# A change to a kernel

A Trainium2 kernel in raw Bass. Each change is traced through the code before it is run; then its result is given, and at the end why.

## The inputs

From the reference program:

~~~python
D_MODEL = 1024
BATCH = 1
SEQ = 256
DEPTH = 2
HEAD_DIM = 64
SB_HEADS = D_MODEL // 256
SB_WIDTH = SB_HEADS * HEAD_DIM
CV_WIDTH = D_MODEL // 4
CV_KERNEL = 31
DL_HEADS = D_MODEL // 128
DL_WIDTH = DL_HEADS * HEAD_DIM
MIX_WIDTH = SB_WIDTH + CV_WIDTH + DL_WIDTH
IN_WIDTH = 3 * SB_WIDTH + 2 * CV_WIDTH + 3 * DL_WIDTH
DL_PATTERN = ((128, 1), (512, 4), (2048, 16))
BLOCK = 128
ROPE_THETA = 10000.0
N_MEM = 256
X_HEADS = 4
X_HEAD_DIM = D_MODEL // X_HEADS
D_FF = 2816
FFN_KERNEL = 3
EPS = 1e-6
kernel_name = 'hybrid_stickbreak_conformer_dilated'
_drawn_inputs = setup_inputs
def setup_inputs(seed: int = 0) -> dict:
    key = jax.random.key(seed)
    ks = jax.random.split(key, 32)
    f32 = jnp.float32
    def dense(k, shape, fan_in):
        return jax.random.normal(k, shape, f32) * (fan_in ** -0.5)
    def gain(k, shape):
        return 1.0 + 0.02 * jax.random.normal(k, shape, f32)
    def bias(k, shape):
        return 0.02 * jax.random.normal(k, shape, f32)
    offset = jax.random.randint(ks[2], (BATCH, 1), 0, 1024, dtype=jnp.int32)
    positions = (offset + jnp.arange(SEQ, dtype=jnp.int32)[None, :]).astype(jnp.int32)
    return {
        'x': jax.random.normal(ks[0], (BATCH, SEQ, D_MODEL), f32),
        'mem': jax.random.normal(ks[1], (BATCH, N_MEM, D_MODEL), f32),
        'positions': positions,
        'mix_norm_pre': gain(ks[3], (DEPTH, D_MODEL)),
        'w_in': dense(ks[4], (DEPTH, D_MODEL, IN_WIDTH), D_MODEL),
        'cv_w': dense(ks[5], (DEPTH, CV_KERNEL, CV_WIDTH), CV_KERNEL),
        'cv_b': bias(ks[6], (DEPTH, CV_WIDTH)),
        'cv_ln_g': gain(ks[7], (DEPTH, CV_WIDTH)),
        'cv_ln_b': bias(ks[8], (DEPTH, CV_WIDTH)),
        'cv_pw_w': dense(ks[9], (DEPTH, CV_WIDTH, CV_WIDTH), CV_WIDTH),
        'cv_pw_b': bias(ks[10], (DEPTH, CV_WIDTH)),
        'w_out': dense(ks[11], (DEPTH, MIX_WIDTH, D_MODEL), MIX_WIDTH),
        'mix_norm_post': gain(ks[12], (DEPTH, D_MODEL)),
        'x_norm_pre': gain(ks[13], (DEPTH, D_MODEL)),
        'mem_norm': gain(ks[14], (DEPTH, D_MODEL)),
        'x_wq': dense(ks[15], (DEPTH, D_MODEL, D_MODEL), D_MODEL),
        'x_wk': dense(ks[16], (DEPTH, D_MODEL, D_MODEL), D_MODEL),
        'x_wv': dense(ks[17], (DEPTH, D_MODEL, D_MODEL), D_MODEL),
        'x_wo': dense(ks[18], (DEPTH, D_MODEL, D_MODEL), D_MODEL),
        'x_norm_post': gain(ks[19], (DEPTH, D_MODEL)),
        'ffn_norm_pre': gain(ks[20], (DEPTH, D_MODEL)),
        'ffn_w_up': dense(ks[21], (DEPTH, D_MODEL, 2 * D_FF), D_MODEL),
        'ffn_conv_w': dense(ks[22], (DEPTH, FFN_KERNEL, 2 * D_FF), FFN_KERNEL),
        'ffn_conv_b': bias(ks[23], (DEPTH, 2 * D_FF)),
        'ffn_w_down': dense(ks[24], (DEPTH, D_FF, D_MODEL), D_FF),
        'ffn_norm_post': gain(ks[25], (DEPTH, D_MODEL)),
    }
def setup_inputs(seed=0):
    import zlib
    import numpy as np
    out = dict(_drawn_inputs(seed))
    spreads = {}
    factors = {'cv_ln_g': 3.689,
     'cv_ln_b': 4.655,
     'mix_norm_post': 2.884,
     'x_norm_pre': 3.329,
     'x_norm_post': 3.29,
     'ffn_norm_pre': 2.988,
     'ffn_conv_b': 2.858,
     'ffn_norm_post': 4.114,
     'cv_pw_b': 2.975}
    for name, (base, spread) in spreads.items():
        noise = np.random.default_rng([zlib.crc32(name.encode()), seed]).standard_normal(out[name].shape)
        drawn = base * np.exp(spread * noise) if base else spread * noise
        out[name] = jnp.asarray(drawn.astype(out[name].dtype))
    for name, factor in factors.items():
        out[name] = (out[name] * factor).astype(out[name].dtype)
    return out
~~~

## The kernel

This version passes the check below. Parts that the changes do not touch are left out, as marked.

~~~python
from contextlib import ExitStack
import numpy as np
import concourse.bass as bass
from concourse import mybir
F32 = mybir.dt.float32
F32R = mybir.dt.float32r
BF16 = mybir.dt.bfloat16
I32 = mybir.dt.int32
ACT = mybir.ActivationFunctionType
ALU = mybir.AluOpType
AX_X = mybir.AxisListType.X
P = 128
# ... lines 13 to 15 left out
TOK = SEQ // P
# ... lines 17 to 25 left out
NT = 512
HALF = HD // 2
UNITS = 2
GW = UNITS * NT
# ... lines 30 to 33 left out
G_IN = G_WK0 + PER_TILE
G_DLQ, G_CV, G_DLK, G_DLV, G_SBQK, G_SBV = (G_IN + i * PER_TILE for i in range(6))
# ... lines 36 to 43 left out
GROUPS = G_DOWN + 2 * DOWN_GROUPS
RING = 4
AHEAD = RING - 1
# ... lines 47 to 79 left out
        self.engine, self.sem, self.n = engine, sem, 0
# ... lines 81 to 87 left out
    def __init__(self, sem, per_layer, before=0, unit=1):
        self.sem, self.per_layer, self.before, self.unit = sem, per_layer, before, unit
    def at(self, layer, n):
        return (layer * self.per_layer + (self.before + n)) * self.unit
def hybrid_trunk(nc, x, mem, pos, consts, gains, params, pw, stream, out):
    with ExitStack() as ctx:
        def sb(name, cols, dt=F32):
            return ctx.enter_context(nc.sbuf_tensor(name, [P, cols], dt))
        def signal(name, per_layer, before=0, unit=1):
            return Signal(ctx.enter_context(nc.semaphore(name)), per_layer, before, unit)
# ... lines 98 to 106 left out
        held_hi = nc.alloc_sbuf_tensor_at("held_hi", [P, HELD * GW], F32R, offset=base + held_at)
        held_lo = nc.alloc_sbuf_tensor_at("held_lo", [P, HELD * GW], F32R, offset=base + held_at + HELD * GW * 4)
        assert held_at + 2 * HELD * GW * 4 <= ARENA * 4
        raw = sb("raw", RING * GW)
        whi = sb("whi", RING * GW, F32R)
        wlo = sb("wlo", RING * GW, F32R)
# ... lines 113 to 175 left out
        xpT_at = held_at + 2 * HELD * GW * 4
        assert xpT_at + 2 * SEQ * 4 <= ARENA * 4
        xpT_lo = nc.alloc_sbuf_tensor_at("xpT_lo", [P, 2 * SEQ], F32R, offset=base + xpT_at)
        def home(g):
            hi, lo = (held_hi, held_lo) if held(g) else (whi, wlo)
            s = slice(g % RING * GW, (g % RING + 1) * GW)
            return hi[:, s], lo[:, s]
# ... lines 183 to 187 left out
        psA = ctx.enter_context(nc.psum_tensor("psAB", [P, 2, NT], F32))
        psAB = [psA[:, 0], psA[:, 1]]
# ... lines 190 to 201 left out
        attended = accs[1][1][:, 0:SEQ]
# ... lines 203 to 209 left out
        first_at = lambda t, b: TOK * b + t + 1
# ... lines 211 to 219 left out
        mult = cst[:, CC_MUL:CC_MUL + AW]
        raw_in = [signal(f"raw_in{s}", GROUPS // RING, unit=16) for s in range(RING)]
        w_hi = signal("w_hi", GROUPS)
        w_lo = signal("w_lo", GROUPS)
        w_used = signal("w_used", GROUPS, before=RING)
        mem0_in = signal("mem0_in", 0, before=1, unit=16)
        mem1_in = signal("mem1_in", 0, before=1, unit=16)
        head_in = signal("head_in", 0, before=1, unit=16)
        cst_in = signal("cst_in", 0, before=1, unit=16)
        x_in = [[signal(f"x{t}_in{n}", 0, before=1, unit=16) for n in range(2)] for t in range(TOK)]
        pos_in = signal("pos_in", 0, before=1, unit=16)
        trig_arg = signal("trig_arg", 0, before=1)
        trig_ready = signal("trig_ready", 0, before=1)
        gain0_in = signal("gain0_in", 0, before=1, unit=16)
        gain0_tr = signal("gain0_tr", 0, before=1)
        gain0_cols = signal("gain0_cols", 0, before=1)
        root_spread = signal("root_spread", 0, before=1)
# ... lines 237 to 242 stand in the diff
        mem_gains_tr = signal("mem_gains_tr", 0, before=1)
        gpost_in = signal("gpost_in", 3, before=1, unit=16)
        par_in = signal("par_in", 2, before=2, unit=16)
        idle_set = signal("idle_set", 0, before=1)
        mem_sq = signal("mem_sq", 0, before=TOK)
        mem_ms = signal("mem_ms", 0, before=TOK)
        mem_rs = signal("mem_rs", 0, before=TOK)
        mg_done = signal("mg_done", 0, before=TOK)
        mt_tr = signal("mt_tr", 0, before=2 * TOK)
        mt_base = signal("mt_base", 0, before=2 * TOK)
        mem_cols_in = signal("mem_cols_in", 0, before=1)
        mt_hi = signal("mt_hi", 2, before=2)
        mt_lo = signal("mt_lo", 2, before=2)
# ... lines 256 to 261 left out
        xt_hi = signal("xt_hi", 3 * 2 * TOK)
        xt_lo = signal("xt_lo", 3 * 2 * TOK)
# ... lines 264 to 287 left out
        dlv_in = signal("dlv_in", TOK)
# ... lines 289 to 369 left out
        def _(sp_):
            def group(g):
                slot = g % RING
                sp_.dma_start(raw[:, slot * GW:(slot + 1) * GW], stream[load_order(g)]).then_inc(raw_in[slot].sem, 16)
# ... lines 374 to 386 left out
            for g in range(RING, DEPTH * GROUPS):
                sp_.wait_ge(w_lo.sem, g + 1 - RING)
# ... lines 389 to 460 left out
        def _(act):
            own = Chain(act, act_chain)
            def memory_base(t):
                for b in range(2):
                    act.wait_ge(mt_tr.sem, 2 * t + b + 1)
                    act.activation(memn[:, t * D + b * NT:t * D + (b + 1) * NT], psCD[b], ACT.Copy).then_inc(mt_base.sem, 1)
            def memory_hi(layer, b):
                act.wait_ge(mem_cols_in.sem, 1)
                act.wait_ge(mt_base.sem, 2 * TOK)
                for c in range(4 * b, 4 * b + 4):
                    e = act.activation(mem_part(mT_hi, c), mem_chunk(c), ACT.Copy, scale=mem_gain(layer, c))
                e.then_inc(mt_hi.sem, 1)
            def split_group(l, g):
                s = g % RING
                act.wait_ge(raw_in[s].sem, raw_in[s].at(l, g // RING + 1))
                act.wait_ge(w_used.sem, w_used.at(l, used_before(g)))
                act.activation(home(g)[0], raw[:, s * GW:(s + 1) * GW], ACT.Copy).then_inc(w_hi.sem, 1)
# ... lines 478 to 490 left out
                act.activation(junk[:, t * D:(t + 1) * D], memn[:, t * D:(t + 1) * D], ACT.Square,
                               accum_out=st(S_YSQ + t)).then_inc(mem_sq.sem, 1)
            def first_input_hi(t, b, n=4):
                act.wait_ge(gain0_cols.sem, 1)
                act.wait_ge(x0_tr.sem, 1)
                if t or b:
                    act.wait_ge(xt_tr.sem, first_at(t, b))
                for c in range(n):
                    e = act.activation(x_chunks(0, b, t)[:, c], first_block(t, b, c), ACT.Copy,
                                       scale=gain0[:, 4 * b + c:4 * b + c + 1])
                e.then_inc(xt_hi.sem, 1)
            act.dma_start(cst[:, 0:CC_TRI], consts[:, 0:CC_TRI]).then_inc(head_in.sem, 16)
            act.dma_start(gain_rows, gains[0, MIX_PRE, :].rearrange("(k p) -> k p", p=P)).then_inc(gain0_in.sem, 16)
# ... lines 504 to 510 stand in the diff
            first_input_hi(1, 1)
            split_group(0, 2)
            split_group(0, 3)
            for l in range(DEPTH):
                split_to = [RING]
                def split(upto):
                    upto = min(upto, GROUPS * (DEPTH - l) - 1)
                    for g in range(split_to[0], upto + 1):
                        split_group(l, g)
                    split_to[0] = max(split_to[0], upto + 1)
                def square_y(t, n, bank_set):
                    act.activation(junk[:, t * D + n * NT:t * D + (n + 1) * NT], y_banks[bank_set][t],
                                   ACT.Square, accum_out=st(S_YSQ + 2 * t + n)).then_inc(y_sq.sem, 1)
# ... lines 524 to 563 left out
                def input_hi(i, t):
                    for b in range(2):
                        act.wait_ge(xt_tr.sem, xt_tr.at(l, 2 * TOK * i + 2 * t + b + 1))
                        act.activation(x_chunks(0, b, t), blocks(psCD[b]), ACT.Copy).then_inc(xt_hi.sem, 1)
                def transposed_in(dst, src, g_end, arrived):
                    act.wait_ge(w_used.sem, w_used.at(l, g_end))
                    for b in range(2):
                        act.activation(dst[:, b * 2 * SEQ:(b + 1) * 2 * SEQ], src[b], ACT.Copy).then_inc(arrived.sem, 1)
                def v_rows(n, src, g_end):
                    act.wait_ge(w_used.sem, w_used.at(l, g_end))
                    for t in range(TOK):
                        act.activation(V[:, t * D + n * NT:t * D + (n + 1) * NT], src[t], ACT.Copy).then_inc(V_in.sem, 1)
                def exp_pair(c):
                    for r in range(2):
                        act.wait_ge(nb_ready.sem, nb_ready.at(l, 2 * c + r + 1))
                        for q, (a, b) in enumerate(((0, P), (P, AW))):
                            p = sms[c % 2][r][:, a:b]
                            e = act.activation(p, p, ACT.Exp, bias=st(S_NB + 4 * (c % 2) + 2 * r + q),
                                               scale=HD ** -0.5)
                        e.then_inc(exp_done.sem, 1)
                def scale_pair(c):
                    for r in range(2):
                        act.wait_ge(den_ready.sem, den_ready.at(l, 2 * c + r + 1))
                        for q, (a, b) in enumerate(((0, P), (P, AW))):
                            p = sms[c % 2][r][:, a:b]
                            e = act.activation(p, p, ACT.Copy, scale=st(S_RDEN + 4 * (c % 2) + 2 * r + q))
                        e.then_inc(p_ready.sem, 1)
                def p_columns(c):
                    for r in range(2):
                        act.wait_ge(p_tr.sem, p_tr.at(l, 2 * c + r + 1))
                        if c and not r:
                            act.wait_ge(o_done.sem, o_done.at(l, c))
                        act.activation(pT[:, r, :], psCD[r][:, 0:AW], ACT.Copy).then_inc(pT_in.sem, 1)
                def mixed_hi(chunk, ready, n, src, bias=None):
                    act.wait_ge(ready.sem, ready.at(l, n))
                    act.activation(oT_hi[:, chunk * SEQ:(chunk + 1) * SEQ], src,
                                   ACT.Copy if bias is None else ACT.Identity,
                                   bias=0.0 if bias is None else bias).then_inc(mix_hi.sem, 1)
                def softplus_pair(c):
# ... lines 603 to 607 left out
                    if c == 0:
                        p_columns(3)
                    act.activation(sp, sp, ACT.Ln, bias=1.0).then_inc(sp0_ready.sem, 1)
                def keep_hi(c):
                    act.wait_ge(sp_ready.sem, sp_ready.at(l, c + 1))
                    act.activation(sp_hi[:, :], sp, ACT.Copy).then_inc(sp_hi_in.sem, 1)
# ... lines 614 to 640 left out
                def columns(dst, ready, arrived):
                    for t in range(TOK):
                        act.wait_ge(ready.sem, ready.at(l, t + 1))
                        act.activation(dst[:, :, t * P:(t + 1) * P], blocks(psCD[t]), ACT.Copy).then_inc(arrived.sem, 1)
# ... lines 645 to 662 left out
                split(G_DLV + 1 + AHEAD)
                columns(dkT, kr_tr, dkT_in)
                split(G_DLV + 3 + AHEAD)
                act.wait_ge(cst_in.sem, 16)
                act.activation(signs[:, :], cst[:, CC_TRI:CC_TRI + 2 * P], ACT.Copy).then_inc(signs_in.sem, 1)
                act.wait_ge(w_used.sem, w_used.at(l, G_DLV + PER_TILE))
                for t in range(TOK):
                    if not l:
                        act.wait_ge(h_rs.sem, t + 1)
                    act.activation(dlv[:, t * NT:(t + 1) * NT], accs[1][t][:, :], ACT.Copy,
                                   scale=1.0 if l else st(S_HRS + t)).then_inc(dlv_in.sem, 1)
                split(G_SBQK + AHEAD)
                act.preload_act_table_set("natural_log_exp_and_others")
                exp_pair(0)
# ... lines 677 to 693 stand in the diff
                    act.wait_ge(w_used.sem, w_used.at(l, G_SBQK + PER_TILE))
                    act.activation(sbT[:, 2:4], by_half(accs[0][1][:, :]), ACT.Copy).then_inc(sbT_in.sem, 1)
                split(G_SBV + AHEAD)
                scale_pair(3)
                mixed_hi(6, o_done, 3, attended)
                softplus_pair(0)
                split(G_SBV + 1 + AHEAD)
                keep_hi(0)
                act.wait_ge(w_used.sem, w_used.at(l, G_SBV + PER_TILE // 2))
                for t in range(TOK):
                    rows_t = slice(t * SB_W, (t + 1) * SB_W)
                    e = act.activation(sbv[:, rows_t], accs[1][0][:, rows_t], ACT.Copy, scale=1.0 if l else st(S_HRS + t))
                e.then_inc(sbv_in.sem, 1)
                split(G_WK1 + AHEAD)
                mixed_hi(7, o_done, 4, attended)
# ... lines 709 to 737 left out
                def rows_out(bank_set, dst, g_end):
                    act.wait_ge(w_used.sem, w_used.at(l, g_end))
                    for t in range(TOK):
                        act.activation(dst[:, t * NT:(t + 1) * NT], accs[bank_set][t][:, :], ACT.Copy).then_inc(rows_in.sem, 1)
# ... lines 742 to 750 left out
                def xp_columns(hd):
# ... lines 752 to 754 left out
                    act.activation(xpT_hi[:, :], psCD[0][:, :], ACT.Copy).then_inc(xpT_in.sem, 1)
                def values_hi(hd):
                    act.wait_ge(V_in.sem, V_in.at(l, 2 * TOK))
                    act.wait_ge(w_used.sem, w_used.at(l, G_XQ + PER_TILE + 2))
                    act.activation(of_head(V_hi, hd), of_head(V, hd), ACT.Copy).then_inc(v_hi.sem, 1)
                def crossed_hi(hd):
                    act.wait_ge(xo_done.sem, xo_done.at(l, hd + 1))
                    act.activation(oT_hi[:, hd * 2 * SEQ:(hd + 1) * 2 * SEQ], crossed_bank[hd % 2],
                                   ACT.Copy).then_inc(xo_hi.sem, 1)
                for b in range(2):
                    split(G_XQ + PER_TILE + 2 * b)
                    cols = slice(b * 4 * SEQ, (b + 1) * 4 * SEQ)
                    act.activation(mT_hi[:, cols], KT[:, cols], ACT.Copy).then_inc(k_hi.sem, 1)
# ... lines 768 to 770 left out
                for t in range(TOK):
                    act.wait_ge(rows_tr.sem, rows_tr.at(l, t + 1))
                    act.activation(by_chunk(qT_hi)[:, 0:4, t * P:(t + 1) * P], blocks(psCD[t]), ACT.Copy).then_inc(qT_in.sem, 1)
# ... lines 774 to 778 left out
                def queries_hi(b, done, n):
                    act.wait_ge(done.sem, done.at(l, n))
                    act.activation(qT_hi[:, (4 + 2 * b) * SEQ:(6 + 2 * b) * SEQ], accs[1][b][:, :],
                                   ACT.Copy).then_inc(qT_in.sem, 1)
# ... lines 783 to 817 left out
                def up_low(j):
# ... lines 819 to 821 left out
                    for n in range(2):
                        act.activation(ffu[:, n * 2 * SEQ:(n + 1) * 2 * SEQ].rearrange("p (c n) -> p c n", c=2),
                                       up_pair(j, n)[:, :, SEQ:2 * SEQ], ACT.Copy).then_inc(u_lo.sem, 1)
# ... lines 825 to 830 left out
                def gate_hi(j):
                    act.wait_ge(gv_done.sem, gv_done.at(l, j + 1))
                    act.activation(gT_tile(j, 0), ffg[j % 2], ACT.Copy).then_inc(g_hi.sem, 1)
# ... lines 834 to 859 left out
        def _(dve):
            own = Chain(dve, dve_chain)
            tiny = lambda c: st(c, TOK)
            def split_group(l, g):
                s = g % RING
                cols = slice(s * GW, (s + 1) * GW)
                dve.wait_ge(w_hi.sem, w_hi.at(l, g + 1))
                hi, lo = home(g)
                dve.tensor_tensor(lo, raw[:, cols], hi.bitcast(F32), ALU.subtract).then_inc(w_lo.sem, 1)
# ... lines 869 to 916 left out
                dve.scalar_tensor_tensor(st(S_HMS + t), st(S_HSQ + 2 * t + 1), 1.0 / D, st(S_H0 + t),
                                         ALU.mult, ALU.add).then_inc(h_ms.sem, 1)
            def norm_scale(l, i, t, n_gain):
                dve.wait_ge(gpre_in.sem, gpre_in.at(l, n_gain))
                dve.wait_ge(h_rs.sem, h_rs.at(l, TOK * i + t + 1))
                for n in range(2):
                    cols = slice(t * D + n * NT, t * D + (n + 1) * NT)
                    dve.scalar_tensor_tensor(xn[:, cols], h[:, cols], st(S_HRS + t),
                                             gpre[:, n * NT:(n + 1) * NT], ALU.mult, ALU.mult).then_inc(xn_ready.sem, 1)
            def first_input_rest():
                dve.wait_ge(xt_tr.sem, 1)
                for c in range(2, 4):
                    e = dve.tensor_scalar(x_chunks(0, 0, 0)[:, c], first_block(0, 0, c), gain0[:, c:c + 1], None,
# ... lines 930 to 942 stand in the diff
                    cols = slice(2 * t * HALF, 2 * (t + 1) * HALF)
                    own.link(dve.tensor_scalar(trig0[:, cols], trig[:, cols], st(S_HRS + t), None, ALU.mult))
# ... lines 945 to 953 stand in the diff
            first_input_lo(1, 1)
            split_group(0, 2)
            split_group(0, 3)
            angles_first()
            for l in range(DEPTH):
                split_to = [RING]
                def split(upto):
                    upto = min(upto, GROUPS * (DEPTH - l) - 1)
                    for g in range(split_to[0], upto + 1):
                        split_group(l, g)
                    split_to[0] = max(split_to[0], upto + 1)
                def input_lo(i, t):
                    for b in range(2):
                        dve.wait_ge(xt_hi.sem, xt_hi.at(l, 2 * TOK * i + 2 * t + b + 1))
                        dve.tensor_tensor(x_chunks(1, b, t), blocks(psCD[b]),
                                          x_chunks(0, b, t).bitcast(F32), ALU.subtract).then_inc(xt_lo.sem, 1)
# ... lines 970 to 1070 left out
                def scores_max(c):
                    w = 4 * (c % 2)
                    for r in range(2):
                        dve.wait_ge(s_done.sem, s_done.at(l, 2 * c + r + 1))
                        if c >= 2:
                            dve.wait_ge(p_tr.sem, p_tr.at(l, 2 * (c - 2) + r + 1))
                        own.link(dve.memset(st(S_MX + w + 2 * r, 2), -3e38))
                        for q, (a, b) in enumerate(((0, P), (P, AW))):
                            e = dve.tensor_tensor_reduce(sms[c % 2][r][:, a:b], score_banks(c)[r][:, a:b], negm[:, a:b], 1.0,
                                                         -3e38, ALU.add, ALU.max, st(S_MX + w + 2 * r + q))
                        own.link(e)
                        dve.tensor_scalar(st(S_NB + w + 2 * r, 2), st(S_MX + w + 2 * r, 2), -HD ** -0.5,
                                          None, ALU.mult).then_inc(nb_ready.sem, 1)
# ... lines 1084 to 1093 left out
                def mixed_lo(n, chunk, src, bias=None):
                    dve.wait_ge(mix_hi.sem, mix_hi.at(l, n))
                    cols = slice(chunk * SEQ, (chunk + 1) * SEQ)
                    if bias is None:
                        e = dve.tensor_tensor(oT_lo[:, cols], src, oT_hi[:, cols].bitcast(F32), ALU.subtract)
                    else:
                        e = dve.scalar_tensor_tensor(oT_lo[:, cols], src, bias, oT_hi[:, cols].bitcast(F32),
                                                     ALU.add, ALU.subtract)
                    e.then_inc(mix_lo.sem, 1)
                def conv_taps(lo, hi):
                    for j in range(lo, hi):
                        for c in range(2):
                            w = par[:, PC_CVW + c * CV_K + j:PC_CVW + c * CV_K + j + 1]
                            src, acc = gpad[:, c, j:j + SEQ], cacc[:, c * SEQ:(c + 1) * SEQ]
                            if j == 1:
                                dve.wait_ge(tap0.sem, tap0.at(l, c + 1))
                            else:
                                dve.wait_ge(own.sem, own.n - (0 if j == CV_K - 1 and c else 1))
                            e = dve.scalar_tensor_tensor(acc, src, w, acc, ALU.mult, ALU.add)
                            if j < CV_K - 1:
                                own.n += 1
                                e.then_inc(own.sem, 1)
                            else:
                                e.then_inc(conv_done.sem, 1)
# ... lines 1118 to 1182 left out
                if l:
                    conv_taps(1, 4)
                    split(G_DLK + AHEAD)
                    conv_taps(4, 6)
                    split(G_DLK + 1 + AHEAD)
                    conv_taps(6, 8)
                    split(G_DLK + 2 + AHEAD)
                    conv_taps(8, 9)
                    split(G_DLK + 3 + AHEAD)
                else:
# ... lines 1193 to 1196 left out
                    conv_taps(1, 3)
                    split(g_wk0 + 2 + AHEAD)
                    conv_taps(3, 5)
                    split(g_wk0 + 3 + AHEAD)
                    conv_taps(5, 7)
                    split(G_DLK + 1 + AHEAD)
                    conv_taps(7, 9)
                    split(G_DLK + 3 + AHEAD)
                rope(0, kr, G_DLK + PER_TILE, k_roped)
                split(G_DLV + AHEAD)
                conv_taps(9, 11)
                split(G_DLV + 1 + AHEAD)
                conv_taps(11, 13)
                split(G_DLV + 2 + AHEAD)
                split(G_DLV + 3 + AHEAD)
                dve.wait_ge(cst_in.sem, 16)
                scores_max(0)
                scores_max(1)
                probabilities(0)
                split(G_SBQK + AHEAD)
# ... lines 1217 to 1234 stand in the diff
                split(G_SBV + AHEAD)
                mixed_lo(3, 6, attended)
                conv_taps(19, 23)
                sb_keep(0)
                split(G_SBV + 1 + AHEAD)
                keep_lo(0)
                split(G_WK1 + AHEAD)
                mixed_lo(4, 7, attended)
                split(G_WK1 + 1 + AHEAD)
                sb_between(0)
                conv_taps(23, 25)
                split(G_WK1 + 2 + AHEAD)
                conv_taps(25, 26)
                sb_masked(1)
                split(G_WK1 + 3 + AHEAD)
                conv_taps(26, 29)
                sb_keep(1)
                conv_taps(29, 30)
                keep_lo(1)
                conv_taps(30, CV_K)
                split(G_WV0 + 1 + AHEAD)
                mixed_lo(5, 0, accs[0][0][:, 0:SEQ])
# ... lines 1257 to 1267 left out
                mixed_lo(6, 1, psAB[1][:, 0:SEQ])
                split(G_OUT + AHEAD)
                for c in range(2):
                    mixed_lo(7 + c, 2 + c, psCD[c][:, 0:SEQ], par[:, PC_PWB + c:PC_PWB + c + 1])
# ... lines 1272 to 1353 left out
                def up_sum(j):
                    for n in range(2):
                        dve.wait_ge(u_lo.sem, u_lo.at(l, 2 * (j - 2) + n + 1))
                        lo = ffu[:, n * 2 * SEQ:(n + 1) * 2 * SEQ].rearrange("p (c n) -> p c n", c=2)
                        e = dve.tensor_tensor(lo, up_pair(j, n)[:, :, 0:SEQ], lo, ALU.add)
# ... lines 1359 to 1413 left out
        def _(pe):
# ... lines 1415 to 1420 left out
            def memory_gains():
                pe.wait_ge(mem_gains_in.sem, 16 * DEPTH)
                pe.matmul(psAB[0][:, 0:DEPTH * KC], mem_gains, ident[0:DEPTH * KC, 0:DEPTH * KC], start=True,
                          stop=True).then_inc(mem_gains_tr.sem, 1)
            def first_memory(t):
                pe.wait_ge(mg_done.sem, mg_done.at(0, t - TOK + 1))
                for b in range(2):
                    if t:
                        pe.wait_ge(mt_base.sem, b + 1)
                    else:
                        pe.wait_ge(xt_lo.sem, 2 * TOK)
                    flip(psCD[b], xn[:, t * D + b * NT:t * D + (b + 1) * NT]).then_inc(mt_tr.sem, 1)
            def first_input(t, b):
# ... lines 1434 to 1439 stand in the diff
                    flip(psCD[0], h, 2).then_inc(x0_tr.sem, 1)
                    flip(psAB[1], h[:, 2 * P:], 2).then_inc(xt_tr.sem, 1)
            def idle_products(n):
                for i in range(n):
                    pe.matmul(accs[1][0][:, :], idle[:, :], idle[:, :].unsqueeze(1).to_broadcast([P, NT // P, P]),
                              start=True, stop=True)
            def spread_roots():
                for t in range(TOK):
# ... lines 1448 to 1460 stand in the diff
                    per = GW // width
                    for g in range(g0, g0 + groups):
                        s = g % RING
                        pe.wait_ge(w_lo.sem, w_lo.at(l, g + 1))
                        for u in range(per):
                            k = k0 + (g - g0) * per + u
                            c = k if order is None else order[k]
                            cols = slice(s * GW + u * width, s * GW + (u + 1) * width)
                            for t in range(TOK):
                                a_hi = hi[:, c * step + t * P:c * step + (t + 1) * P]
                                a_lo = lo[:, c * step + t * P:c * step + (t + 1) * P]
                                pe.matmul(outs[t], a_hi, whi[:, cols], start=k == 0, stop=False)
                                pe.matmul(outs[t], a_hi, wlo[:, cols], start=False, stop=False)
                                e = pe.matmul(outs[t], a_lo, whi[:, cols], start=False, stop=k == k_of - 1)
                        e.then_inc(w_used.sem, 1)
                def transposed_product(g0, groups, rhs, outs, k0=0, k_of=KC):
                    hi, lo, step = rhs
                    for g in range(g0, g0 + groups):
                        s = g % RING
                        pe.wait_ge(w_lo.sem, w_lo.at(l, g + 1))
                        for u in range(UNITS):
                            k = k0 + (g - g0) * UNITS + u
                            toks = slice(k * step, k * step + SEQ)
                            for c in range(4):
                                cols = slice(s * GW + u * NT + c * P, s * GW + u * NT + (c + 1) * P)
                                dst = feature_chunk(outs, c)[:, 0:SEQ]
                                pe.matmul(dst, whi[:, cols], hi[:, toks], start=k == 0 and c % 2 == 0, stop=False)
                                pe.matmul(dst, whi[:, cols], lo[:, toks], start=False, stop=False)
                                e = pe.matmul(dst, wlo[:, cols], hi[:, toks], start=False,
                                              stop=k == KC - 1 and c % 2 == 1)
                        e.then_inc(w_used.sem, 1)
                def halves_product(j, first=0, groups=PER_TILE):
                    g0, end = G_UP + j * PER_TILE, first + groups
                    def joined(i):
                        s = (g0 + i) % RING
                        for u in range(UNITS):
                            k = i * UNITS + u
                            both = xT[:, 2 * k * SEQ:2 * (k + 1) * SEQ]
                            for c in range(4):
                                cols = slice(s * GW + u * NT + c * P, s * GW + u * NT + (c + 1) * P)
                                e = pe.matmul(up_halves(j, c), whi[:, cols], both, start=k == 0, stop=k == KC - 1)
                        return e
                    def low_weights(i):
                        s = (g0 + i) % RING
                        for u in range(UNITS):
                            k = i * UNITS + u
                            hi = xT[:, 2 * k * SEQ:2 * k * SEQ + SEQ]
                            for c in range(4):
                                cols = slice(s * GW + u * NT + c * P, s * GW + u * NT + (c + 1) * P)
                                e = pe.matmul(up_halves(j, c)[:, 0:SEQ], wlo[:, cols], hi, start=False, stop=False)
                        return e
                    while first < end:
                        pair = range(first, min(first + 2, end))
                        last = PER_TILE - 1 in pair
                        for i in pair:
                            if i < PER_TILE - 1:
                                pe.wait_ge(w_hi.sem, w_hi.at(l, g0 + i + 1))
                                joined(i)
                        for i in pair:
                            pe.wait_ge(w_lo.sem, w_lo.at(l, g0 + i + 1))
# ... lines 1521 to 1528 left out
                def first_product(i, g0, lhs, outs):
                    hi, lo, step = lhs
                    for t in range(TOK):
                        for g in range(g0, g0 + PER_TILE):
                            s = g % RING
                            if t == 0:
                                pe.wait_ge(w_lo.sem, w_lo.at(l, g + 1))
                                if g == g0 + PER_TILE - 1:
                                    inputs(i, 1)
                            if (g - g0) * UNITS % 4 == 0:
                                pe.wait_ge(xt_lo.sem, xt_lo.at(l, 2 * TOK * i + 2 * t + (g - g0) * UNITS // 4 + 1))
                            for u in range(UNITS):
                                k = (g - g0) * UNITS + u
                                cols = slice(s * GW + u * NT, s * GW + (u + 1) * NT)
                                a_hi = hi[:, k * step + t * P:k * step + (t + 1) * P]
                                a_lo = lo[:, k * step + t * P:k * step + (t + 1) * P]
                                pe.matmul(outs[t], a_hi, whi[:, cols], start=k == 0, stop=False)
                                pe.matmul(outs[t], a_hi, wlo[:, cols], start=False, stop=False)
                                e = pe.matmul(outs[t], a_lo, whi[:, cols], start=False, stop=k == KC - 1)
                            if t == TOK - 1:
                                e.then_inc(w_used.sem, 1)
                def one_tile(g, lhs, dst, k0, t, opens, closes):
                    hi, lo, step = lhs
                    whi_g, wlo_g = home(g)
                    for u in range(UNITS):
                        a = slice((k0 + u) * step + t * P, (k0 + u) * step + (t + 1) * P)
                        cols = slice(u * NT, (u + 1) * NT)
                        pe.matmul(dst, hi[:, a], whi_g[:, cols], start=opens and u == 0, stop=False)
                        pe.matmul(dst, hi[:, a], wlo_g[:, cols], start=False, stop=False)
                        e = pe.matmul(dst, lo[:, a], whi_g[:, cols], start=False, stop=closes and u == UNITS - 1)
                    return e
                def last_product(steps, lhs, k_of, order=None):
                    hi, lo, step = lhs
                    for t in range(TOK):
                        for g, k0, outs, ends in steps if not t else sorted(steps):
                            if not t:
                                pe.wait_ge(w_lo.sem, w_lo.at(l, g + 1))
                            s = g % RING
                            for u in range(UNITS):
                                c = k0 + u if order is None else order[k0 + u]
                                cols = slice(s * GW + u * NT, s * GW + (u + 1) * NT)
                                a_hi = hi[:, c * step + t * P:c * step + (t + 1) * P]
                                a_lo = lo[:, c * step + t * P:c * step + (t + 1) * P]
                                pe.matmul(acc[outs][t], a_hi, whi[:, cols], start=False, stop=False)
                                pe.matmul(acc[outs][t], a_hi, wlo[:, cols], start=False, stop=False)
                                e = pe.matmul(acc[outs][t], a_lo, whi[:, cols], start=False,
# ... lines 1575 to 1581 left out
                def inputs(i, t):
                    for b in range(2):
                        pe.wait_ge(xn_ready.sem, xn_ready.at(l, 2 * (TOK * i + t) + b + 1))
                        if t:
                            pe.wait_ge(xt_lo.sem, xt_lo.at(l, 2 * TOK * i + b + 1))
# ... lines 1587 to 1591 left out
                def dl_scores(c):
                    for r in range(2):
                        if c >= 2:
                            pe.wait_ge(nb_ready.sem, nb_ready.at(l, 2 * (0 if c == 2 else 2) + r + 1))
                        q, k = (a[r * HD:(r + 1) * HD, c, :] for a in (dqT, dkT))
                        bank = score_banks(c)[r]
                        pe.matmul(bank[:, 0:P], q[:, 0:P], k[:, 0:P], start=True, stop=True)
                        pe.matmul(bank[:, P:AW], q[:, P:SEQ], k, start=True, stop=True).then_inc(s_done.sem, 1)
# ... lines 1600 to 1632 left out
                        o, v0 = bank[r * HD:(r + 1) * HD, :], (2 * c + r) * HD
                        a = sb_w[c][:, r * AW:(r + 1) * AW]
                        pe.matmul(o[:, 0:SEQ], sbv[:, v0:v0 + HD], a[:, 0:SEQ], start=True, stop=False)
                        e = pe.matmul(o[:, P:SEQ], sbv[:, SB_W + v0:SB_W + v0 + HD], a[:, SEQ:AW],
                                      start=False, stop=True)
                    e.then_inc(sbo_done.sem, 1)
                g_wk0, g_dlq, g_cv = first_groups(l)
                if l:
                    pe.wait_ge(mt_lo.sem, mt_lo.at(l - 1, 2))
                    transposed_product(g_wk0, 2, M, psAB)
                    inputs(0, 0)
                    transposed_product(g_wk0 + 2, 2, M, psAB, k0=4)
                if l:
                    first_product(0, g_dlq, X, acc[0])
# ... lines 1647 to 1673 stand in the diff
                    first_pass(low_x, 1, 1)
                    first_pass(low_w, 1, 0)
                    first_pass(low_w, 1, 1).then_inc(w_used.sem, 1)
                    first_pass(both_hi, 2, 0)
                    first_pass(low_x, 2, 0)
                    first_pass(both_hi, 2, 1)
                    first_pass(low_x, 2, 1)
                    first_pass(low_w, 2, 0)
                    first_pass(low_w, 2, 1).then_inc(w_used.sem, 1)
                    first_pass(both_hi, 3, 0)
                    first_pass(both_hi, 3, 1)
                    first_pass(low_x, 3, 0)
                    first_pass(low_x, 3, 1)
                    first_pass(low_w, 3, 0)
                    first_pass(low_w, 3, 1).then_inc(w_used.sem, 1)
# ... lines 1689 to 1702 left out
                    pe.wait_ge(mt_lo.sem, mt_lo.at(0, 0))
                    transposed_product(g_wk0 + 2, 2, M, psAB, k0=4)
                    rows_to_columns(qr, q_roped, 0, q_tr)
                product(G_DLK, PER_TILE, X, acc[0])
                pe.wait_ge(gpad_in.sem, gpad_in.at(l, 1))
                pe.wait_ge(tap0.sem, tap0.at(l, 1))
                product(G_DLV, 2, X, acc[1])
                pe.wait_ge(dqT_in.sem, dqT_in.at(l, TOK))
                rows_to_columns(kr, k_roped, 0, kr_tr)
                product(G_DLV + 2, 2, X, acc[1], k0=4)
                pe.wait_ge(dkT_in.sem, dkT_in.at(l, TOK))
                pe.wait_ge(KT_in.sem, KT_in.at(l, 2))
                dl_scores(0)
                dl_scores(1)
# ... lines 1717 to 1731 stand in the diff
                        if not t:
                            pe.wait_ge(w_lo.sem, w_lo.at(l, g + 1))
                        for u in range(2 * UNITS):
                            k = (g - G_SBV) * 2 * UNITS + u
                            cols = slice(g % RING * GW + u * SB_W, g % RING * GW + (u + 1) * SB_W)
                            dst = accs[1][0][:, t * SB_W:(t + 1) * SB_W]
                            a_hi = xT[:, 2 * k * SEQ + t * P:2 * k * SEQ + (t + 1) * P]
                            a_lo = xT[:, (2 * k + 1) * SEQ + t * P:(2 * k + 1) * SEQ + (t + 1) * P]
                            pe.matmul(dst, a_hi, whi[:, cols], start=k == 0, stop=False)
                            pe.matmul(dst, a_hi, wlo[:, cols], start=False, stop=False)
                            e = pe.matmul(dst, a_lo, whi[:, cols], start=False, stop=k == KC - 1)
                        if t:
                            e.then_inc(w_used.sem, 1)
# ... lines 1745 to 1837 left out
                def last_queries(g, b, units):
                    pe.wait_ge(w_lo.sem, w_lo.at(l, g + 1))
                    for u in units:
                        k = KC - UNITS + u
                        x_hi, x_lo = (xT[:, (2 * k + part) * SEQ:(2 * k + part + 1) * SEQ] for part in range(2))
                        for c in range(2 * b, 2 * b + 2):
                            cols = slice(g % RING * GW + u * NT + c * P, g % RING * GW + u * NT + (c + 1) * P)
                            dst = feature_chunk(acc[1], c)[:, 0:SEQ]
                            pe.matmul(dst, whi[:, cols], x_hi, start=False, stop=False)
                            pe.matmul(dst, whi[:, cols], x_lo, start=False, stop=False)
# ... lines 1848 to 1868 left out
                def wo(hd, n, t):
                    at = wo_groups.index((hd, n))
                    if not t:
                        pe.wait_ge(w_lo.sem, w_lo.at(l, G_XO + at + 1))
# ... lines 1873 to 1899 left out
                def up(i, t):
                    g = G_UP + i
                    if not t:
                        pe.wait_ge(w_lo.sem, w_lo.at(l, g + 1))
                    k0 = i % HELD * UNITS
                    if k0 % 4 == 0:
                        pe.wait_ge(xt_lo.sem, xt_lo.at(l, 4 * TOK + 2 * t + k0 // 4 + 1))
# ... lines 1907 to 1945 left out
def _weight_groups(a):
    def tiles(w, width=NT):
        k, n = w.shape
        per = GW // width
        v = w.reshape(k // P // per, per, P, n // width, width)
        return v.transpose(3, 0, 2, 1, 4).reshape(-1, P, GW)
# ... lines 1952 to 1987 left out
    before = np.concatenate([np.arange(SEQ)[None, :] > i, j > i], axis=1)
# ... lines 1989 to 2016 left out
~~~

## The check

Each version is built for the chip and then run in the instruction-level simulator with its race detector on. The run must end, and the outputs must be finite and agree with the reference within bounds. A version can fail by a data race, a semaphore race, a deadlock, NaN or inf, wrong values, a read of memory that it has not written, or a refusal by the build. The simulator fills memory that was never written with NaN and refuses most reads of bytes that still belong to an earlier tile.

## Change 1, to the kernel above

~~~diff
--- before.py
+++ after.py
@@ -237,6 +237,8 @@
         root_row_in = signal("root_row_in", 0, before=1)
         gate_scaled = signal("gate_scaled", 0, before=1)
         x0_hi_rest = signal("x0_hi_rest", 0, before=1)
+        x0_lo_first = signal("x0_lo_first", 0, before=1)
+        w0_hi_first = signal("w0_hi_first", 0, before=1)
         x0_tr = signal("x0_tr", 0, before=1)
         gpre_in = signal("gpre_in", 3, unit=16)
         mem_gains_in = signal("mem_gains_in", 0, before=1, unit=16)
@@ -504,7 +506,8 @@
             act.wait_ge(half_set.sem, 1)
             own.link(act.activation(junk[:, 0:1], st(S_POW), ACT.Sin))
             first_input_hi(0, 0, 2)
-            split_group(0, 0)
+            act.wait_ge(raw_in[0].sem, raw_in[0].at(0, 1))
+            act.activation(whi[:, NT:GW], raw[:, NT:GW], ACT.Copy).then_inc(w_hi.sem, 1)
             first_input_hi(1, 0)
             split_group(0, 1)
             first_input_hi(0, 1)
@@ -677,17 +680,17 @@
                 scale_pair(0)
                 split(G_SBQK + 1 + AHEAD)
                 exp_pair(1)
+                split(G_SBQK + 2 + AHEAD)
                 p_columns(0)
                 scale_pair(1)
+                exp_pair(2)
+                split(G_SBQK + 3 + AHEAD)
                 mixed_hi(4, o_done, 1, attended)
-                split(G_SBQK + 2 + AHEAD)
-                exp_pair(2)
                 p_columns(1)
                 scale_pair(2)
-                split(G_SBQK + 3 + AHEAD)
+                exp_pair(3)
+                p_columns(2)
                 mixed_hi(5, o_done, 2, attended)
-                p_columns(2)
-                exp_pair(3)
                 if l:
                     transposed_in(sbT.rearrange("p c n -> p (c n)"), [a[:, :] for a in accs[0]], G_SBQK + PER_TILE, sbT_in)
                 else:
@@ -930,13 +933,16 @@
                                           ALU.mult)
                 e.then_inc(x0_hi_rest.sem, 1)
                 dve.wait_ge(x0_hi_rest.sem, 1)
-            def first_input_lo(t, b):
+            def first_weights_hi():
+                dve.wait_ge(raw_in[0].sem, raw_in[0].at(0, 1))
+                dve.tensor_copy(whi[:, 0:NT], raw[:, 0:NT]).then_inc(w0_hi_first.sem, 1)
+            def first_input_lo(t, b, lo=0, hi=4):
                 dve.wait_ge(xt_hi.sem, first_at(t, b))
-                for c in range(4):
+                for c in range(lo, hi):
                     e = dve.scalar_tensor_tensor(x_chunks(1, b, t)[:, c], first_block(t, b, c),
                                                  gain0[:, 4 * b + c:4 * b + c + 1],
                                                  x_chunks(0, b, t)[:, c].bitcast(F32), ALU.mult, ALU.subtract)
-                e.then_inc(xt_lo.sem, 1)
+                e.then_inc((xt_lo if hi == 4 else x0_lo_first).sem, 1)
             def first_angles_scaled():
                 dve.wait_ge(trig_ready.sem, 1)
                 for t in range(TOK):
@@ -945,9 +951,12 @@
             dve.wait_ge(gain0_tr.sem, 1)
             dve.tensor_copy(gain0, psAB[0][:, 0:KC]).then_inc(gain0_cols.sem, 1)
             dve.wait_ge(gain0_cols.sem, 1)
+            first_weights_hi()
+            first_input_lo(0, 0, 0, 2)
+            dve.wait_ge(w0_hi_first.sem, 1)
+            split_group(0, 0)
             first_input_rest()
-            first_input_lo(0, 0)
-            split_group(0, 0)
+            first_input_lo(0, 0, 2, 4)
             first_input_lo(1, 0)
             split_group(0, 1)
             first_input_lo(0, 1)
@@ -1217,18 +1226,18 @@
                 conv_taps(13, 14)
                 split(G_SBQK + 1 + AHEAD)
                 probabilities(1)
+                scores_max(2)
+                split(G_SBQK + 2 + AHEAD)
                 conv_taps(14, 16)
-                scores_max(2)
                 mixed_lo(1, 4, attended)
                 probabilities(2)
-                split(G_SBQK + 2 + AHEAD)
+                scores_max(3)
+                split(G_SBQK + 3 + AHEAD)
+                conv_taps(16, 17)
+                mixed_lo(2, 5, attended)
                 if not l:
                     dve.wait_ge(w_used.sem, w_used.at(l, G_SBQK + PER_TILE))
                     dve.tensor_tensor(sbT[:, 0:2], by_half(accs[0][0][:, :]), by_token(2), ALU.mult).then_inc(sbT_in.sem, 1)
-                scores_max(3)
-                mixed_lo(2, 5, attended)
-                split(G_SBQK + 3 + AHEAD)
-                conv_taps(16, 17)
                 probabilities(3)
                 conv_taps(17, 19)
                 sb_masked(0)
@@ -1434,6 +1443,8 @@
                 pe.wait_ge(x_in[t][b].sem, 16)
                 if t:
                     pe.wait_ge(gain0_cols.sem, 1)
+                    if b:
+                        pe.wait_ge(xt_lo.sem, first_at(0, 0))
                 if t or b:
                     flip(first_bank(t, b), h[:, t * D + b * NT:t * D + (b + 1) * NT]).then_inc(xt_tr.sem, 1)
                 else:
@@ -1448,13 +1459,12 @@
                     pe.wait_ge(h_rs.sem, t + 1)
                     e = pe.transpose(psAB[1][:, t * P:(t + 1) * P], st(S_HRS + t).to_broadcast([P, P]), ident)
                 e.then_inc(root_spread.sem, 1)
-            idle_products(7)
+            idle_products(8)
             pe.wait_ge(head_in.sem, 16)
             pe.wait_ge(gain0_in.sem, 16)
             pe.matmul(psAB[0][:, 0:KC], gain_rows, ident[0:KC, 0:KC], start=True, stop=True).then_inc(gain0_tr.sem, 1)
             first_input(0, 0)
-            idle_products(3)
-            first_input(1, 0)
+            idle_products(2)
             for l in range(DEPTH):
                 def product(g0, groups, lhs, outs, k0=0, k_of=KC, width=NT, order=None):
                     hi, lo, step = lhs
@@ -1647,27 +1657,34 @@
                 else:
                     def first_pass(which, g, t):
                         hi_w, hi_x = which
-                        if not t:
-                            pe.wait_ge((w_hi if hi_w else w_lo).sem, g + 1)
-                        pe.wait_ge((xt_hi if hi_x else xt_lo).sem, first_at(t, g // 2))
+                        if hi_x or t or g:
+                            pe.wait_ge((xt_hi if hi_x else xt_lo).sem, first_at(t, g // 2))
+                        else:
+                            pe.wait_ge(x0_lo_first.sem, 1)
                         if g == 1 and not t:
                             pe.wait_ge(x0_hi_rest.sem, 1)
                         w, a0 = (whi if hi_w else wlo), (0 if hi_x else SEQ) + t * P
                         for u in range(UNITS):
                             k = g * UNITS + u
+                            if not t:
+                                if k == 0 and hi_w and hi_x:
+                                    pe.wait_ge(w0_hi_first.sem, 1)
+                                else:
+                                    pe.wait_ge((w_hi if hi_w else w_lo).sem, g + 1)
                             e = pe.matmul(acc[0][t], xT[:, 2 * k * SEQ + a0:2 * k * SEQ + a0 + P],
                                           w[:, g * GW + u * NT:g * GW + (u + 1) * NT],
                                           start=k == 0 and hi_w and hi_x, stop=k == KC - 1 and not hi_w)
                         return e
                     both_hi, low_x, low_w = (True, True), (True, False), (False, True)
                     first_pass(both_hi, 0, 0)
+                    first_input(1, 0)
                     first_pass(low_x, 0, 0)
+                    first_pass(low_w, 0, 0)
                     first_pass(both_hi, 0, 1)
                     first_input(0, 1)
-                    first_pass(low_w, 0, 0)
-                    first_input(1, 1)
                     first_pass(low_w, 0, 1)
                     first_pass(both_hi, 1, 0)
+                    first_input(1, 1)
                     first_pass(both_hi, 1, 1)
                     first_pass(low_x, 0, 1).then_inc(w_used.sem, 1)
                     first_pass(low_x, 1, 0)
@@ -1717,15 +1734,15 @@
                 transposed_product(G_SBQK, 1, X, acc[0])
                 transposed_product(G_SBQK + 1, 1, X, acc[0], k0=2)
                 dl_flip(0)
+                dl_scores(2)
+                pe.wait_ge(dlv_in.sem, dlv_in.at(l, TOK))
                 transposed_product(G_SBQK + 2, 1, X, acc[0], k0=4)
-                pe.wait_ge(dlv_in.sem, dlv_in.at(l, TOK))
                 dl_values(0)
-                dl_scores(2)
                 dl_flip(1)
+                dl_scores(3)
                 transposed_product(G_SBQK + 3, 1, X, acc[0], k0=6)
                 pe.wait_ge(mix_lo.sem, mix_lo.at(l, 1))
                 dl_values(1)
-                dl_scores(3)
                 dl_flip(2)
                 def stick_values(t):
                     for g in range(G_SBV, G_SBV + PER_TILE // 2):
~~~

### Trace

1. Hunks.
 - Signals `x0_lo_first` and `w0_hi_first` are added.
 - ACT prologue: `split_group(0, 0)` becomes an activation of only `whi[:, NT:GW]`, which increments `w_hi`.
 - ACT attention: `split`, `exp_pair`, `p_columns` and `mixed_hi` are reordered (sms, pT, psCD, oT_hi).
 - DVE prologue: a copy to `whi[:, 0:NT]` is added, `first_input_lo(0, 0)` is cut into chunks 0-1 and 2-3, and `split_group(0, 0)` moves earlier.
 - DVE attention: `scores_max(2)`, `scores_max(3)`, splits, conv taps and mixed_lo move.
 - PE `first_input`: (1,1) gains a wait on `xt_lo`.
 - PE idle counts go from 7 and 3 to 8 and 2, and `first_input(1, 0)` moves.
 - PE `first_pass`: new waits and a new order over accs[0] and `w_used`.
 - PE attention: `dl_scores(2)`, `dl_scores(3)` and the dlv wait move.

2. Group 0, high half. Does every reader of `whi[:, 0:1024]` see both writers? DVE writes 0:512 and increments `w0_hi_first`; ACT writes 512:1024 and increments `w_hi` to 1. On PE, `first_pass(both_hi, 0, 0)` at u=0 has k=0 and waits `w0_hi_first` 1; at u=1 it waits `w_hi` 1. Next, `low_x` at k=0 fails the `hi_w and hi_x` test and waits `w_hi` 1, already met. DVE runs `dve.wait_ge(w0_hi_first.sem, 1)` and then `split_group(0, 0)`, which waits `w_hi` 1, so the subtraction over all 1024 columns sees both halves. That explicit wait also covers the same-engine read-after-write that the Trainium skill's VectorE page says DRAIN does not make safe.

3. What of the lost `act.wait_ge(w_used.sem, w_used.at(l, used_before(g)))`? `w_used` has before=RING, and nothing has used the slot before group 0, so it guarded no earlier reader. The raw slot is reloaded by SP after `w_lo` reaches 1, which DVE raises after its own copy was awaited and after ACT's `w_hi`. Group 4's overwrite of whi slot 0 follows `w_used` 1, given at `low_x(0, 1)`. All of both_hi, low_x and low_w for g=0, t=0 and 1 are issued by then, and the TensorE page states matmuls complete in program order. The copy runs SBUF fp32 to SBUF F32R on VectorE, a destination dtype that `first_input_rest` already writes there through x_chunks.

4. The cut low input. `first_input_lo(0, 0, 0, 2)` waits `xt_hi` 1, raised by ACT's `first_input_hi(0, 0, 2)` after chunks 0 and 1. `gain0_cols` was awaited just before. It raises `x0_lo_first`. After `first_input_rest`, which ends with a wait on `x0_hi_rest`, the call with (2, 4) reads chunks 2 and 3 of the high part and raises `xt_lo` to 1. On PE, `low_x(0, 0)` touches k=0,1 only and waits `x0_lo_first`; `low_x(1, 0)` touches k=2,3, waits `xt_lo` ≥ first_at(0,0)=1. Counts stay 1, 2, 3, 4 for (0,0), (1,0), (0,1), (1,1).

5. Transposes against PSUM readers. `flip(psCD[0], h, 2)` and `flip(psAB[1], ...)` hold the first block. The old `low_x(0, 0)` waited `xt_lo` 1, so both later flips followed DVE's reads of psAB[1]; now it waits only for chunks 0-1. Is psAB[1] overwritten early? For (1,1) the new `pe.wait_ge(xt_lo.sem, first_at(0, 0))` closes whichever of these two banks it uses. For (0,1) no such wait is present. If its bank is psCD[0], ACT's `xt_hi` 1 and DVE's `x0_lo_first` 1 have both been met. If psAB[0], `gain0_cols` was met in (1,0), which covers DVE's copy of the gains. psAB[1] would be exposed. The lines of `first_bank` are left out, so this stays unproven. No printed line places (0,1) there.

6. Prologue progress. PE: (0,0) flips, both_hi(0,0) needs `xt_hi` 1, `w0_hi_first` and `w_hi` 1. ACT gives `xt_hi` and then `w_hi`; DVE gives `w0_hi_first` right after gain0. PE then issues (1,0), so `xt_tr` becomes 2 and ACT's `first_input_hi(1, 0)` gives `xt_hi` 2. `low_w(0, 0)` needs `w_lo` 1, which DVE gives from those values only. `both_hi(0, 1)` needs `xt_hi` 2, then (0,1) gives `xt_tr` 3. `both_hi(1, 0)` needs `x0_hi_rest` and `w_hi` 2, while (1,1) needs `xt_lo` 1. Nothing needed there sits behind (1,1). Each accs[0] bank opens with both_hi k=0: t=0 first, then t=1 before `low_w(0, 1)`. No add precedes its start.

7. Attention, sms and statistics. `scores_max(2)` writes sms[0] and S_NB columns 0-3; ACT and PE had read those for pair 0. It waits `p_tr` 1 and 2, so flip 0 is done, which follows `scale_pair(0)` and hence `exp_pair(0)`. `scores_max(3)` waits `p_tr` 3 and 4 for sms[1]. `dl_scores(2)` waits `nb_ready` 1, 2; `dl_scores(3)` waits 5, 6, so each score bank is read before reuse. Does `dl_scores(2)` ahead of the dlv wait overwrite accs[1]? `dl_scores(0)` already runs before that wait, behind `KT_in`, and pair 2's wait on pair 0's maximum points to the same banks. The `score_banks` line is left out. accs[1][1] is written by `dl_values(0)`, still after `dlv_in`.

8. Attention progress, by hand. PE flip(0), scores(2). ACT split +2 (group SBQK+5) needs `w_used` through SBQK+1, issued before flip(0). ACT p_columns(0), then scale_pair(1) from DVE's probabilities(1). DVE scores_max(2) has flip(0) and scores(2), so ACT exp_pair(2) proceeds. PE SBQK+2 runs, so ACT split +3 (SBQK+6) proceeds. PE values(0) lets mixed_hi(4), then DVE mixed_lo(1) proceed. PE flip(1) has `p_ready` of pair 1; scores(3) has `nb_ready` 5, 6. DVE probabilities(2), then scores_max(3). ACT p_columns(1) has `o_done` 1. PE values(1) has `mix_lo` 1 and pT. ACT scale_pair(2), exp_pair(3); PE flip(2); ACT p_columns(2) has `o_done` 2; mixed_hi(5); DVE mixed_lo(2). The chain ends without a cycle, though the bodies of `dl_flip`, `dl_values` and `probabilities` are left out.

9. Did `mixed_lo(2, 5)` ahead of sbT create a loop? It needs flip(2) and values(1), both placed before the PE code that could consume sbT. The sbT line needs `w_used` through SBQK+3, also issued earlier. On conv taps, the ranges still join 13, 14, 16, 17, 19, and the waits on `own.n - 1` only tighten with links between them.

10. Idle products write accs[1][0], which the product at `g_cv` opens afresh; 8 and 2 alter timing only.

11. Weighing. No certain fault was found. The riskiest new access is the group 0 high half split between two engines, closed by `pe.wait_ge(w0_hi_first.sem, 1)` and DVE's matching wait. The remaining doubt is the unseen bank of `first_input(0, 1)`, which would be a data race on psAB[1]. The forecast is that the version should pass.

Verdict before the run: it passes the check (chance of passing: 86 in 100).

### Result

The version passed the check. It also gave the right result on a Trainium2 chip.

## Why change 1 passed

A near version failed with a data race:

~~~text
PsumBankConflict: PSUM bank conflict (core 0): PE WRITE(psAB) and the earlier DVE READ(psAB) both use PSUM bank 5, partitions 0-31, and nothing orders them: the earlier instruction is DVE instruction #9 and engine PE is only synchronized with DVE instructions through #7.
[cut]
~~~

From that version to this one:

~~~diff
--- before.py
+++ after.py
@@ -1444,4 +1444,6 @@
                 if t:
                     pe.wait_ge(gain0_cols.sem, 1)
+                    if b:
+                        pe.wait_ge(xt_lo.sem, first_at(0, 0))
                 if t or b:
                     flip(first_bank(t, b), h[:, t * D + b * NT:t * D + (b + 1) * NT]).then_inc(xt_tr.sem, 1)
~~~

The tightest place is the transpose of input block (1,1) in PE's `first_input`. In the old order, `first_pass(low_x, 0, 0)` waited for `xt_lo` at `first_at(0, 0)`, which is 1, before the (1,1) flip, so DVE's first low half was complete. The change makes that pass wait only for `x0_lo_first`, raised after chunks 0 and 1. DVE may then still be reading chunks 2 and 3 through `first_block`, and nothing else ahead of the flip waits for that read.

The passing version restores the order with `if b:` and `pe.wait_ge(xt_lo.sem, first_at(0, 0))` inside `if t:`, so exactly (1,1) waits.

The near version lacks those two lines. Its message names a PE write and an earlier DVE read of psAB in PSUM bank 5, with PE synchronized only through DVE #7 while the read is #9. The added wait stands before the (1,1) flip alone, so that flip is the write; PE had already waited for `x0_hi_rest` in `first_pass(both_hi, 1, 0)`, so the read is the low-half subtraction of chunk 2 or 3. The rule comes from the message and the PSUM page: two engines' accesses to one bank and quadrant need an order.

The trace in hindsight. The forecast was right. Step 5 decided it: it saw that `low_x(0, 0)` no longer implies `xt_lo` 1 and named the added wait that closes (1,1). Its remaining doubt, the bank of `first_input(0, 1)`, rested on the left-out `first_bank` line; the race-checked pass settles it for the simulator. Step 11 called the split high half the riskiest access, whereas the near run shows the (1,1) bank reuse was; that is a ranking, not a false fact. Steps 7 and 8 leaned on left-out `score_banks`, `dl_flip`, `dl_values` and `probabilities`, and the pass settles those doubts for the simulator too.

To carry over. When a wait is weakened from a whole block to its first part, list every later write on that engine that relied on the old wait, PSUM bank reuse included, and find the line that orders each one again.
